# A change to a kernel

A Trainium2 kernel in raw Bass. Each change is traced through the code before it is run; then its result is given, and at the end why.

## The inputs

From the reference program:

~~~python
D_MODEL = 1024
BATCH = 1
SEQ = 512
DEPTH = 2
GRID_W = 64
CTX_LEN = 256
N_MIXERS = 3
BLOCK = 128
ROPE_BASE = 10000.0
RMS_EPS = 1e-6
N_MOD = 6
A_HEADS = 8
A_KV_HEADS = 2
A_GROUP = A_HEADS // A_KV_HEADS
A_HEAD_DIM = D_MODEL // A_HEADS
A_WINDOW = 128
A_SCALE = A_HEAD_DIM ** -0.5
A_QKV = (A_HEADS + 2 * A_KV_HEADS) * A_HEAD_DIM
B_WIDTH = D_MODEL
B_BLOCKS = 4
B_BLOCK_W = B_WIDTH // B_BLOCKS
B_CONV_W = 4
B_CONV_PAD_L = (B_CONV_W - 1) // 2
B_LRU_C = 8.0
C_HEADS = 8
C_NOPE = 128
C_ROPE = 64
C_VDIM = 128
C_Q_RANK = D_MODEL // 2
C_KV_RANK = D_MODEL // 4
C_SCALE = (C_NOPE + C_ROPE) ** -0.5
C_IN = C_Q_RANK + C_KV_RANK + C_ROPE
FFN_HIDDEN = ((8 * D_MODEL + 3 * 256 - 1) // (3 * 256)) * 256
kernel_name = 'hybrid_dit_swa_rglru_mla_interleaved'
~~~

The reference program's inputs, by name, type and shape:

~~~text
x: float32 [1, 512, 1024]
c: float32 [1, 1024]
ctx: float32 [1, 256, 1024]
c_ctx: float32 [1024]
ada_w: float32 [2, 1024, 6144]
ada_b: float32 [2, 6144]
norm_g: float32 [2, 4, 1024]
ffn_w_gu: float32 [2, 1024, 5632]
ffn_w_down: float32 [2, 2816, 1024]
a_w_qkv: float32 [1, 1024, 1536]
a_sinks: float32 [1, 8]
a_w_o: float32 [1, 1024, 1024]
b_w_in: float32 [1, 1024, 2048]
b_conv_w: float32 [1, 4, 1024]
b_conv_b: float32 [1, 1024]
b_lam: float32 [1, 2, 1024]
b_w_a: float32 [1, 2, 4, 256, 256]
b_b_a: float32 [1, 2, 1024]
b_w_x: float32 [1, 2, 4, 256, 256]
b_b_x: float32 [1, 2, 1024]
b_w_out: float32 [1, 1024, 1024]
c_w_in: float32 [0, 1024, 832]
c_g_q: float32 [0, 512]
c_g_kv: float32 [0, 256]
c_w_uq: float32 [0, 512, 1536]
c_w_ukv: float32 [0, 256, 2048]
c_w_out: float32 [0, 1024, 1024]
~~~

## The kernel

This version passes the check below. Parts that the changes do not touch are left out, as marked.

~~~python
from contextlib import ExitStack
import numpy as np
import concourse.bass as bass
from concourse import mybir
F = mybir.dt.float32
R = mybir.dt.float32r
ALU = mybir.AluOpType
ACT = mybir.ActivationFunctionType
AX = mybir.AxisListType.X
P = 128
D = 1024
KT = D // P
SEQ, CTX = 512, 256
TOK = CTX + SEQ
TT = TOK // P
CT = CTX // P
HID = 2816
HT = HID // P
# ... lines 19 to 23 left out
HALF = 512
# ... lines 25 to 36 left out
RG_STREAM = (("in", 0), ("ada", 0, 0), ("ada", 0, 1), ("in", 1), ("ada", 0, 2), ("ada", 0, 3), ("in", 2), ("ada", 1, 0),
             ("in", 3), ("ada", 1, 1), ("bd", 0), ("ada", 1, 2), ("bd", 1), ("ada", 1, 3))
OUT_ORDER = [(0, 0), (0, 1), (0, 2), (1, 0), (1, 1), (1, 2), (0, 3), (1, 3)]
def plan():
    order = [(("ada", a, i), 1) for a in range(4) for i in range(4)]
    for j in range(12):
        order.append((("qkv", j), 1))
        order += [(("ada", a, i), 1) for a, i in QKV_PIECES.get(j, ())]
    order += [(("ada", a, i), 1) for u in range(6) for a, i in UNIT_PIECES[u]]
    for j in range(8):
        order.append((("o", j), 1))
        order += [(("ada", a, i), 1) for a, i in O_PIECES[j]]
    order.append((("ffn", 0), 3 * HT))
    for n in range(NBLK):
        for step in RG_STREAM:
            key = ("ada", 16 + 2 * n + step[1], step[2]) if step[0] == "ada" else (step[0], n, step[1])
            order.append((key, 1))
    order += [(("out", j), 1) for j in range(8)]
    order.append((("ffn", 1), 3 * HT))
# ... lines 56 to 60 left out
ORDER, AT, CHUNKS = plan()
# ... lines 62 to 70 left out
NORMS = [(0, 0, range(0, TT)), (0, 1, range(0, TT)), (1, 0, range(0, TT)), (1, 1, range(CT, TT))]
UPDATES = [(0, 0, range(0, TT)), (0, 1, range(0, TT)), (1, 0, range(CT, TT)), (1, 1, range(CT, TT))]
# ... lines 73 to 75 left out
UPD0 = [0, 6, 12, 16]
UNITS = []
for t in range(TT):
    w0 = 0 if t < CT else max(t - 1, CT)
    nw = 0 if t < CT else min(t + 1, TT - 1) - w0 + 1
# ... lines 81 to 93 left out
ZEROED = 4
def trunk(nc, x_in, c_in, ctx_in, cctx_in, ada_w, ada_b, norm_g, w_gu, w_down, w_qkv, sinks, w_o,
          b_w_in, conv_w, conv_b, lam, w_a, b_a, w_x, b_x, b_w_out,
          rope_c, rope_s, win_mask, eye, sel, sel_c, out):
    with ExitStack() as st:
        def sem(name):
            return st.enter_context(nc.semaphore(name))
# ... lines 101 to 116 left out
        modrow = sb("mod_rows", [5, 2, HALF])
        stat = sb("stat", [P, 3, TT])
        ustat = sb("ustat", [P, 4, TT])
# ... lines 120 to 134 left out
        gate = ar("gate_rows", -40 * K, [P, 2, 2, D])
        x = ar("x", -24 * K, [P, TT, D])
        y = ar("y", 0, [P, TT, D])
        hrow = ar("h_rows", 24 * K, [P, TT, D])
        ntmp = ar("norm_tmp", 48 * K, [P, 4, HALF])
        junk = ar("square_out", 62 * K, [P, D])
        qT = ar("qT", 0, [P, HEADS, TOK])
        kT = ar("kT", 24 * K, [P, KVH, TOK])
        V = ar("V", 30 * K, [P, TT, 2 * P])
        qraw = ar("q_raw", 36 * K, [P, TT, HALF])
        qrot = ar("q_rot", 48 * K, [P, TT - CT, HALF])
        rc = ar("rope_cos", 56 * K, [P, TT - CT, P])
        rs = ar("rope_sin", 58 * K, [P, TT - CT, P])
        rtmp = ar("rope_tmp", 60 * K, [P, 2, HALF])
        S = ar("scores", 36 * K, [P, SR, 2, 5 * P])
        PT = ar("probsT", 56 * K, [P, PR, HALF])
# ... lines 151 to 164 left out
        ps = st.enter_context(nc.psum_tensor("ps", [P, 8, HALF], F))
        raw_landed = [sem(f"raw_landed{i}") for i in range(RING)]
        x_landed = [sem(f"x_landed{i}") for i in range(TT)]
        c_landed, cols_landed, rope_landed = sem("c_landed"), sem("cols_landed"), sem("rope_landed")
        gate_landed = [sem("gates0_landed"), sem("mixer_gate1_landed"), sem("ffn_gate1_landed")]
        sel_landed, att_landed = sem("sel_landed"), sem("att_landed")
        bias_landed = [sem("bias_landed0"), sem("bias_landed1")]
        w_hi, w_lo, w_used = sem("w_hi_ready"), sem("w_lo_ready"), sem("w_used")
        zeroed, start_tr, silu_done, s4_done, cols_done = (
            sem("zeroed"), sem("start_tr"), sem("silu_done"), sem("s4_done"), sem("cols_done"))
        sp_act, sp_dve = sem("sp_act"), sem("sp_dve")
# ... lines 176 to 183 stand in the diff
            sem("s_mm"), sem("s_ctx"), sem("s_win"), sem("s_max"), sem("s_neg"), sem("s_exp"),
            sem("s_den"), sem("s_inv"), sem("s_prob"))
        p_tr, p_moved, pv_mm, o_hi, o_lo = sem("p_tr"), sem("p_moved"), sem("pv_mm"), sem("o_hi"), sem("o_lo")
        y_moved, y_tile, half_ssq, half_mean = sem("y_moved"), sem("y_tile"), sem("half_ssq"), sem("half_mean")
        silu_r, prod_r, ahi_r, alo_r, down_mm, down_add = [], [], [], [], [], []
        for i in range(2):
            silu_r.append(sem(f"silu_ready{i}"))
            prod_r.append(sem(f"prod_ready{i}"))
            ahi_r.append(sem(f"act_hi_ready{i}"))
            alo_r.append(sem(f"act_lo_ready{i}"))
            down_mm.append(sem(f"down_mm{i}"))
            down_add.append(sem(f"down_added{i}"))
        in_act, conv, u_hi, u_lo = sem("in_act"), sem("conv"), sem("u_hi"), sem("u_lo")
        bd_mm, sig, decay_exp, tanh_r, a_sq, iu_r, v_r, sqrt_r, b_r, scan_r, h_r, z_r, z_hi, z_lo = (
            sem("bd_mm"), sem("sigmoid"), sem("decay_exp"), sem("tanh_r"), sem("a_sq"), sem("iu_r"),
            sem("v_r"), sem("sqrt_r"), sem("b_r"), sem("scan_r"), sem("h_r"), sem("z_r"),
# ... lines 200 to 206 stand in the diff
            s = w_gu[li].rearrange("(k p) n -> p k n", p=P)
            return s[:, :, bass.ts(q + (HT if up else 0), P)]
        def down_src(li, q):
            return w_down[li][bass.ts(q, P), :]
        block = st.enter_context(nc.Block())
        @block.sync
        def _(eng):
            def load(n, src, dst=None, v=0):
                if n >= RING:
# ... lines 216 to 220 left out
            def load_cols512(n, w, j, cc):
                load(n, w[2 * j * P:(2 * j + 2) * P, cc * HALF:(cc + 1) * HALF].rearrange("(k p) n -> p k n", p=P), two_by)
            def eight_by(dst):
                return dst.rearrange("p (k n) -> p k n", k=KT)
            def load_ada(a, j):
                li, c = a // 12, a % 12
                load_cols512(AT["ada", a, j], ada_w[li], j, c)
# ... lines 228 to 231 left out
                eng.dma_start(modrow[4:5, a % 2, :], ada_b[li:li + 1, c * HALF:(c + 1) * HALF]).then_inc(bias_landed[a % 2], 16)
            def load_gate_gain(li, m, v):
                g = norm_g[li, 2 * m + 1:2 * m + 2, :].to_broadcast((P, D))
                eng.dma_start(gate[:, v, m, :], g).then_inc(gate_landed[li + li * m], 16)
            def load_ffn(li):
                b = AT["ffn", li]
# ... lines 238 to 249 left out
                down(b + 64, HT - 2)
            eng.dma_start(stage_c[0:8, :], c_in.rearrange("a (t p) -> (a t) p", p=P)).then_inc(c_landed, 16)
            eng.dma_start(stage_c[8:16, :], cctx_in.rearrange("(t p) -> t p", p=P)).then_inc(c_landed, 16)
            eng.dma_start(ident[:, :], eye).then_inc(c_landed, 16)
            gate_loads = [(0, m, v) for m in range(2) for v in range(2)]
            for key, count in ORDER:
                n = AT[key]
                if key[0] == "ada":
                    a, j = key[1:]
                    if a == 4 and j == 0:
# ... lines 260 to 267 stand in the diff
                        eng.dma_start(selb[:, :, :], sel).then_inc(sel_landed, 16)
                        eng.dma_start(selc[:, :], sel_c).then_inc(sel_landed, 16)
                elif key[0] == "qkv":
                    load_cols512(n, w_qkv[0], key[1] % 4, key[1] // 4)
                    if key[1] == 0:
                        eng.dma_start(rc[:, :, :], rope_c).then_inc(rope_landed, 16)
                        eng.dma_start(rs[:, :, :], rope_s).then_inc(rope_landed, 16)
                        eng.dma_start(mask[:, :], win_mask).then_inc(att_landed, 16)
                        eng.dma_start(snk[:, :], sinks[0:1, :].to_broadcast((P, HEADS))).then_inc(att_landed, 16)
                elif key[0] == "o":
                    load_cols512(n, w_o[0], key[1] % 4, key[1] // 4)
                elif key[0] == "out":
                    load_cols512(n, b_w_out[0], OUT_ORDER[key[1]][1], OUT_ORDER[key[1]][0])
                elif key[0] == "in":
# ... lines 282 to 284 left out
                elif key[0] == "bd":
# ... lines 286 to 288 left out
                    for g, w in enumerate((w_a, w_x)):
# ... lines 290 to 292 left out
            for i, t in enumerate(range(CT, TT)):
                wait_x(eng, 3, i)
                eng.dma_start(out[0, (t - CT) * P:(t - CT + 1) * P, :], x[:, t, :]).then_inc(out_sent, 16)
            eng.wait_ge(out_sent, 16 * (TT - CT))
        @block.scalar
        def _(eng):
# ... lines 299 to 305 left out
            def splits_to(end):
                while done[0] < min(end, CHUNKS):
                    split(done[0])
                    done[0] += 1
            def ada_row(a):
                n = AT["ada", a, 3]
                splits_to(n + 3)
                eng.wait_ge(w_used, n + 1)
                if a >= 2:
                    eng.wait_ge(ada_out, a - 1)
                eng.activation(modrow[0:4, a % 2, :], ps[0:4, ada_banks(a)[0], :], ACT.Copy).then_inc(row_moved, 1)
            def square(src, dst, signal, number):
                if last_square:
                    eng.wait_ge(*last_square[-1])
                w = src.shape[-1]
                eng.activation(junk[:, 0:w], src, ACT.Square, accum_out=dst).then_inc(signal, 1)
                last_square.append((signal, number + 1))
            def norm_square(k, i):
# ... lines 324 to 326 left out
                else:
                    wait_x(eng, k - 1, i)
                square(x[:, t, :], stat[:, 0, t:t + 1], n_ssq, NORM_ROW0[k] + i)
            def norm_row(k, i):
                t = NORMS[k][2][i]
                eng.wait_ge(n_rstd, NORM_ROW0[k] + i + 1)
                if k == 2 and i == 0:
                    eng.wait_ge(w_used, AT["ffn", 0] + 3 * HT)
                eng.activation(hrow[:, t, :], x[:, t, :], ACT.Copy, scale=stat[:, 2, t:t + 1]).then_inc(n_row, 1)
# ... lines 336 to 342 stand in the diff
                name, seen = ("o", 0) if k == 0 else ("out", 2 * TT)
                if half:
                    if i < n - 1:
                        eng.wait_ge(y_tile, (0 if k == 0 else TT - 1) + i + 1)
                    else:
                        eng.wait_ge(w_used, AT[name, 7] + 1)
                bank = i if k == 0 else 4 * half + i
                eng.activation(y[:, t, half * HALF:(half + 1) * HALF], ps[:, bank, :], ACT.Copy).then_inc(y_moved, 1)
# ... lines 351 to 361 stand in the diff
                seq = NORM_TR0[k]
                for t0, t1 in NORM_GRP[k]:
                    v = 1 if t0 == 0 else 0
                    for ct in range(KT):
                        eng.wait_ge(n_tr, seq + 1)
                        if seq >= 4:
                            eng.wait_ge(n_lo, seq - 3)
                        eng.activation(ntmp[:, seq % 4, 0:(t1 - t0) * P], ps[:, seq % 8, 0:(t1 - t0) * P], ACT.Identity,
# ... lines 370 to 378 stand in the diff
                        norm_square(kn, i - 2)
                    if kn is not None and 0 <= i - 3 < n:
                        norm_row(kn, i - 3)
            def ffn(li):
                b = AT["ffn", li]
                hw = 384 if li == 0 else HALF
                w = TOK if li == 0 else SEQ
                def gated(n0, q, t, v):
                    eng.wait_ge(w_used, n0 + 2 + 2 * t + v * 12)
                    if not isinstance(q, int) or q >= 2:
                        eng.wait_ge(alo_r[li], q - 1)
                    if li == 0:
                        g, o = ps[:, 4 * t:4 * t + 2, 0:hw], sg[:, t, 0:w].rearrange("p (h w) -> p h w", h=2)
                    else:
                        g, o = ps[:, 4 * t, 0:hw], sg[:, t, 0:w]
                    eng.activation(o, g, ACT.Silu).then_inc(silu_r[li], 1)
                    eng.wait_ge(prod_r[li], q + 1)
                def gated_hi(q, t, par):
                    eng.activation(ahi[:, par, t, 0:w], sg[:, t, 0:w], ACT.Copy).then_inc(ahi_r[li], 1)
                def step(n0, i, par, v):
                    for k in range(1, 5):
                        split(n0 + k, v)
                    gated(n0, 2 * i, 0, v)
                    gated_hi(2 * i, 0, par)
                    split(n0 + 5, v)
                    split(n0 + 6, v)
                    gated(n0, 2 * i + 1, 1, v)
                    gated_hi(2 * i + 1, 1, par)
                splits_to(b + 5)
                gated(b, 0, 0, 0)
                gated_hi(0, 0, 0)
                gated(b, 1, 1, 0)
                gated_hi(1, 1, 0)
                with eng.Fori(0, 5) as v:
                    for s in range(2):
                        step(b + 4 + 6 * s, 1 + s + 2 * v, (1 + s) % 2, v)
                done[0] = b + 65
                splits_to(b + 66)
# ... lines 417 to 423 left out
            for t in range(TT):
                src = ctx_in[0, t * P:(t + 1) * P, :] if t < CT else x_in[0, (t - CT) * P:(t - CT + 1) * P, :]
                eng.dma_start(x[:, t, :], src).then_inc(x_landed[t], 16)
            for a in range(4):
                ada_row(a)
# ... lines 429 to 432 left out
            def qkv_move(cc):
# ... lines 434 to 439 left out
                for t in range(TT):
                    w = HALF if cc < 2 else 2 * P
                    eng.activation(qraw[:, t, 0:w], ps[:, t, 0:w], ACT.Copy).then_inc(qkv_moved, 1)
                    if cc == 2:
                        eng.activation(V[:, t, :], ps[:, t, w:HALF], ACT.Copy).then_inc(qkv_moved, 1)
            def qk_move(cc):
                nh = 4 if cc < 2 else 2
                for t in range(TT):
# ... lines 448 to 452 left out
            for j in range(12):
# ... lines 454 to 456 left out
                for a, i in QKV_PIECES.get(j, ()):
                    if i == 3:
                        ada_row(a)
# ... lines 460 to 488 left out
            for un, (t, g, h0, w0, nw) in enumerate(UNITS):
# ... lines 490 to 497 left out
                eng.activation(hi[:, h0:h0 + 2, t * P:(t + 1) * P],
                               ps[:, 7, 0:2 * P].rearrange("p (h q) -> p h q", h=2), ACT.Copy).then_inc(o_hi, 1)
                for a, i in UNIT_PIECES.get(un, ()):
                    splits_to(AT["ada", a, i] + 2)
                    if i == 3:
                        ada_row(a)
            splits_to(AT["o", 0] + 3)
            for j in range(8):
                n = AT["o", j]
# ... lines 507 to 520 stand in the diff
                for ct in tiles:
                    eng.wait_ge(z_r, ct + 1)
                    eng.activation(hi[:, ct, CTX:TOK], z[:, ct, :], ACT.Copy).then_inc(z_hi, 1)
            def conv_start(n, j):
                q, k = 2 * n + j, 2 - 2 * j
                eng.wait_ge(w_used, AT["in", n, j] + 1)
                if n:
                    eng.wait_ge(iu_r, 4 * n)
                    eng.wait_ge(u_lo, 2 * n)
                w1, cb = cols[:, C_CW + 8 + q:C_CW + 9 + q], cols[:, C_CB + q:C_CB + q + 1]
# ... lines 531 to 540 left out
            def sigmoids(n, d):
# ... lines 542 to 546 left out
                for m in range(2):
                    for g, (dst, col) in enumerate(((rr, C_BA), (ii, C_BX))):
# ... lines 549 to 572 left out
            for n in range(NBLK):
# ... lines 574 to 582 left out
                ada_row(16 + 2 * n)
# ... lines 584 to 600 left out
                ada_row(17 + 2 * n)
                decays(n, 0)
            splits_to(AT["out", 0] + 4)
            decays(NBLK - 1, 1)
            splits_to(AT["out", 0] + 5)
            roots(NBLK - 1)
            for j in range(8):
                n = AT["out", j]
                splits_to(n + 3)
                if j == 3:
# ... lines 611 to 617 stand in the diff
            update_norm(3, None, lambda i: eng.wait_ge(down_add[1], 8 * (HT // 2 - 1) + 2 * i + 2 + ZEROED))
        @block.vector
        def _(eng):
            done = [0]
            def split(n, v=0):
                eng.wait_ge(w_hi, n + 1 + v * 12)
                s = n % RING
                eng.tensor_tensor(wlo[:, s, :], raw[:, s, :], whi[:, s, :].bitcast(F), ALU.subtract).then_inc(w_lo, 1)
            def splits_to(end):
                while done[0] < min(end, CHUNKS):
                    split(done[0])
                    done[0] += 1
            def ada_finish(a):
                li, c = a // 12, a % 12
                m, half = c // 2, c % 2
                eng.wait_ge(ada_out, a + 1)
                if m in (2, 5):
                    gm = m // 3
                    eng.wait_ge(gate_landed[li + li * gm], 64 if li == 0 else 16)
                    for v in range(2 if li == 0 else 1):
                        g = gate[:, v, gm, half * HALF:(half + 1) * HALF]
                        ins = eng.tensor_tensor(g, ps[:, ada_banks(a)[1 - v], :], g, ALU.mult)
                    ins.then_inc(ada_done, 1)
                    return
                idx = m if m < 2 else m - 1
                for v in range(2):
                    src = ps[:, ada_banks(a)[1], 0:8].rearrange("p (t v) -> p v t", v=2)[:, v, :]
                    dst = mod[:, li, idx, 4 * half:4 * half + 4, v]
                    if idx % 2 == 0:
                        ins = eng.tensor_copy(dst, src)
                    else:
                        g0 = C_G + 8 * (2 * li + idx // 2) + 4 * half
                        ins = eng.scalar_tensor_tensor(dst, src, 1.0, cols[:, g0:g0 + 4], ALU.add, ALU.mult)
                ins.then_inc(ada_done, 1)
            def mean(t, src, ssq, number, signal):
                eng.wait_ge(ssq, number + 1)
                eng.tensor_scalar(src[:, 1, t:t + 1], src[:, 0, t:t + 1], 1.0 / D, EPS, ALU.mult, ALU.add).then_inc(signal, 1)
            def update_scale(k, i):
                li, m, tiles = UPDATES[k]
                t = tiles[i]
# ... lines 658 to 676 stand in the diff
                                                     ustat[:, 3, t:t + 1], ALU.mult, ALU.add).then_inc(u_mean, 1)
                        else:
                            mean(tiles[i], ustat, u_ssq, UPD0[ku] + i, u_mean)
                    if 0 <= i - 1 < n:
# ... lines 681 to 690 stand in the diff
                def lo_part(s, t0, t1, ct):
                    eng.wait_ge(n_hi, s + 1)
                    eng.tensor_tensor(lo[:, ct, t0 * P:t1 * P], ntmp[:, s % 4, 0:(t1 - t0) * P],
                                      hi[:, ct, t0 * P:t1 * P].bitcast(F), ALU.subtract).then_inc(n_lo, 1)
                for i, (t0, t1, ct) in enumerate(todo):
                    eng.wait_ge(n_tmp, seq + i + 1)
                    eng.tensor_copy(hi[:, ct, t0 * P:t1 * P], ntmp[:, (seq + i) % 4, 0:(t1 - t0) * P]).then_inc(n_hi, 1)
                    if i:
                        lo_part(seq + i - 1, *todo[i - 1])
                lo_part(seq + len(todo) - 1, *todo[-1])
            def ffn(li):
                b = AT["ffn", li]
                hw = 384 if li == 0 else HALF
                w = TOK if li == 0 else SEQ
                tiles = UPDATES[2 * li + 1][2]
                nd = 2 * len(tiles)
                def product(q, t, par):
                    eng.wait_ge(silu_r[li], q + 1)
                    if li == 0:
                        s, up = sg[:, t, 0:w].rearrange("p (h w) -> p h w", h=2), ps[:, 4 * t + 2:4 * t + 4, 0:hw]
                    else:
                        s, up = sg[:, t, 0:w], ps[:, 4 * t + 2, 0:hw]
                    eng.tensor_tensor(s, s, up, ALU.mult).then_inc(prod_r[li], 1)
                    eng.wait_ge(ahi_r[li], q + 1)
                    eng.tensor_tensor(alo[:, par, t, 0:w], sg[:, t, 0:w], ahi[:, par, t, 0:w].bitcast(F),
                                      ALU.subtract).then_inc(alo_r[li], 1)
                def down_adds(j, last_chunk, v, outputs=range(nd)):
                    for o in outputs:
                        if o < nd - 1:
                            eng.wait_ge(down_mm[li], (nd - 1) * j + o + 1)
                        else:
                            eng.wait_ge(w_used, last_chunk + 1 + v * 12)
                        to = y[:, tiles[o // 2], (o % 2) * HALF:(o % 2 + 1) * HALF]
                        eng.tensor_tensor(to, ps[:, o % 4, :], to, ALU.add).then_inc(down_add[li], 1)
                def step(n0, i, par, v):
                    for k in range(1, 5):
                        split(n0 + k, v)
                    product(2 * i, 0, par)
                    split(n0 + 5, v)
                    split(n0 + 6, v)
                    product(2 * i + 1, 1, par)
                    down_adds(i - 1, n0 + 5, v)
                splits_to(b + 5)
                product(0, 0, 0)
                product(1, 1, 0)
                eng.wait_ge(down_add[li], ZEROED)
                with eng.Fori(0, 5) as v:
                    for s in range(2):
                        step(b + 4 + 6 * s, 1 + s + 2 * v, (1 + s) % 2, v)
                done[0] = b + 65
                splits_to(b + 66)
                return lambda i: down_adds(HT // 2 - 1, b + 65, 0, (2 * i, 2 * i + 1))
# ... lines 743 to 752 left out
            for a in range(4):
                splits_to(AT["ada", a, 3] + 3)
# ... lines 755 to 757 left out
                if a:
                    ada_finish(a - 1)
            ada_finish(3)
            norm_split(0)
            def rope(cc, last):
# ... lines 763 to 765 left out
                for i in range(TT - CT):
# ... lines 767 to 783 left out
            for j in range(12):
                splits_to(AT["qkv", j] + 3)
                if j in QKV_RESULT:
                    ada_finish(QKV_RESULT[j])
# ... lines 788 to 799 left out
            chain(eng.tensor_scalar(sp[:, 2, :], sp[:, 1, :], 2.0, None, ALU.add))
# ... lines 801 to 803 left out
            chain(eng.tensor_scalar(sp[:, 3, :], sp[:, 2, :], 2.0 / 17, 2.0 / 15, ALU.mult, ALU.add))
            for k in range(13, 0, -2):
                chain(eng.tensor_tensor(sp[:, 3, :], sp[:, 3, :], sp[:, 2, :], ALU.mult))
                chain(eng.tensor_scalar(sp[:, 3, :], sp[:, 3, :], 2.0 / k, None, ALU.add))
            chain(eng.tensor_tensor(sp[:, 3, :], sp[:, 3, :], sp[:, 1, :], ALU.mult))
            chain(eng.tensor_scalar(sp[:, 4, :], lamc, -1.0, 0.0, ALU.mult, ALU.max))
            chain(eng.tensor_tensor(sp[:, 4, :], sp[:, 4, :], sp[:, 3, :], ALU.add))
# ... lines 811 to 815 left out
            def maxima(u):
# ... lines 817 to 819 left out
                if nw:
# ... lines 821 to 825 left out
                    eng.tensor_tensor(S[:, b, :, CTX:CTX + w], ps[:, k:k + 2, 0:w], mk, ALU.add).then_inc(s_win, 1)
# ... lines 827 to 833 left out
                eng.tensor_tensor(ses[:, b, :], snk[:, h0:h0 + 2], snm[:, b, :], ALU.add).then_inc(s_neg, 1)
            def normalise(u):
# ... lines 836 to 838 left out
                eng.tensor_tensor(ssum[:, b, :], ssum[:, b, :], ses[:, b, :], ALU.add).then_inc(s_den, 1)
# ... lines 840 to 847 left out
            for un, (t, g, h0, w0, nw) in enumerate(UNITS):
                if un + 1 < NU:
                    normalise(un + 1)
                if un in UNIT_RESULT:
                    ada_finish(UNIT_RESULT[un])
                if un + 2 < NU:
                    maxima(un + 2)
                eng.wait_ge(o_hi, un + 1)
                eng.tensor_tensor(lo[:, h0:h0 + 2, t * P:(t + 1) * P], ps[:, 7, 0:2 * P].rearrange("p (h q) -> p h q", h=2),
                                  hi[:, h0:h0 + 2, t * P:(t + 1) * P].bitcast(F), ALU.subtract).then_inc(o_lo, 1)
                for a, i in UNIT_PIECES.get(un, ()):
                    splits_to(AT["ada", a, i] + 2)
            for j in range(8):
# ... lines 861 to 872 stand in the diff
                for ct in tiles:
                    eng.wait_ge(z_hi, ct + 1)
                    eng.tensor_tensor(lo[:, ct, CTX:TOK], z[:, ct, :], hi[:, ct, CTX:TOK].bitcast(F),
                                      ALU.subtract).then_inc(z_lo, 1)
            def taps(n, j):
                q = 2 * n + j
                k0 = 12 * n + 6 * j
                step = 0
                for k, dt in ((0, -1), (2, 1), (3, 2)):
                    wk = cols[:, C_CW + 8 * k + q:C_CW + 8 * k + q + 1]
                    for s, (t0, t1, src) in enumerate(((0, CTX, ps[:, 2 - 2 * j, 0:CTX]), (CTX, TOK, ps[:, 3 - 2 * j, :]))):
# ... lines 884 to 889 left out
                        eng.scalar_tensor_tensor(u[:, j, t0 + a:t0 + e], src[:, a + dt:e + dt], wk,
                                                 u[:, j, t0 + a:t0 + e], ALU.mult, ALU.add).then_inc(conv, 1)
                        step += 1
            def inputs(n, d):
                for m in range(2):
# ... lines 895 to 897 left out
                    eng.scalar_tensor_tensor(rr[d][:, m, :], a2[m][:, :], 1.0, rr[d][:, m, :],
                                             ALU.add, ALU.mult).then_inc(v_r, 1)
            def scans(n, d):
                a, b, h = aa[d], rr[d], ii[d]
                for m in range(2):
# ... lines 903 to 907 left out
                    if d == 0:
                        eng.tensor_tensor_scan(h[:, m, 0:CTX], a[:, m, 0:CTX], b[:, m, 0:CTX], 0.0,
                                               ALU.mult, ALU.add).then_inc(scan_r, 1)
# ... lines 911 to 913 left out
                        eng.tensor_tensor_scan(hsum[:, m, :], a[:, m, CTX:TOK], b[:, m, CTX:TOK],
                                               h[:, m, CTX - 1:CTX], ALU.mult, ALU.add).then_inc(scan_r, 1)
                    else:
                        eng.tensor_tensor_scan(h[:, m, 0:CTX][:, ::-1], a[:, m, 0:CTX][:, ::-1],
                                               b[:, m, 0:CTX][:, ::-1], 0.0, ALU.mult, ALU.add).then_inc(scan_r, 1)
                        eng.wait_ge(scan_r, 2 * s + 1)
                        eng.tensor_tensor_scan(h[:, m, CTX:TOK][:, ::-1], a[:, m, CTX:TOK][:, ::-1],
                                               b[:, m, CTX:TOK][:, ::-1], h[:, m, 0:1],
                                               ALU.mult, ALU.add).then_inc(scan_r, 1)
# ... lines 923 to 925 left out
            for n in range(NBLK):
# ... lines 927 to 930 left out
                if n:
                    ada_finish(15 + 2 * n)
# ... lines 933 to 941 left out
                ada_finish(16 + 2 * n)
# ... lines 943 to 951 left out
                inputs(n, 0)
            splits_to(AT["out", 0] + 4)
            ada_finish(23)
            inputs(NBLK - 1, 1)
            splits_to(AT["out", 0] + 5)
            scans(NBLK - 1, 0)
            splits_to(AT["out", 0] + 6)
            scans(NBLK - 1, 1)
            for j in range(8):
# ... lines 961 to 967 stand in the diff
        @block.gpsimd
        def _(eng):
            def rstd(src, t, means, number, signal):
                eng.wait_ge(means, number + 1)
                eng.tensor_tensor(src[:, 2, t:t + 1], src[:, 1, t:t + 1], mhalf[:, :], ALU.pow).then_inc(signal, 1)
            def update_norm(ku, kn):
                li, m, tiles = UPDATES[ku]
                n = len(tiles)
# ... lines 976 to 985 stand in the diff
            eng.memset(mhalf[:, :], -0.5).then_inc(zeroed, 1)
            eng.wait_ge(zeroed, 2)
            for i in range(TT):
                rstd(stat, i, n_mean, i, n_rstd)
                eng.wait_ge(n_rstd, i + 1)
                eng.tensor_scalar(hrow[:, i, :], x[:, i, :], stat[:, 2, i:i + 1], None, ALU.mult).then_inc(n_row, 1)
            for cc in range(3):
                w = HALF if cc < 2 else 2 * P
                for i in range(TT - CT):
                    r = 4 * cc + i
# ... lines 996 to 1002 stand in the diff
            for n in range(NBLK):
                for e in (2 * n, 2 * n + 1):
                    for m in range(2):
                        d = e % 2
                        eng.wait_ge(sig, 4 * e + 2 * m + 2)
                        eng.tensor_tensor(ii[d][:, m, :], ii[d][:, m, :], u[:, m, :], ALU.mult).then_inc(iu_r, 1)
                for m in range(2):
                    eng.wait_ge(scan_r, 8 * n + 4 + 2 * m + 2)
                    eng.tensor_tensor(hsum[:, m, :], hsum[:, m, :], ii[1][:, m, CTX:TOK], ALU.add).then_inc(h_r, 1)
                    eng.wait_ge(h_r, 2 * n + m + 1)
# ... lines 1013 to 1019 stand in the diff
        @block.tensor
        def _(eng):
            def mm3(to, a_hi, a_lo, b_hi, b_lo, start, stop):
                eng.matmul(to, a_hi, b_hi, start=start, stop=False)
                eng.matmul(to, a_hi, b_lo, start=False, stop=False)
                return eng.matmul(to, a_lo, b_hi, start=False, stop=stop)
            def ready(n, v=0):
                eng.wait_ge(w_lo, n + 1 + v * 12)
            def ada_piece(a, j):
                acc, n = ada_banks(a)[0], AT["ada", a, j]
                if j == 0 and a in (5, 6, 11, 12):
                    eng.wait_ge(ada_done, a)
                elif j == 0 and a >= 2:
                    eng.wait_ge(row_moved, a if a >= 4 else a - 1)
                ready(n)
                for kk in range(2):
                    k = 2 * j + kk
                    for part in (whi, wlo):
                        ins = eng.matmul(ps[:, acc, :], s4[:, k, :], part[:, n % RING, kk * HALF:(kk + 1) * HALF],
# ... lines 1039 to 1052 left out
                        ins = eng.matmul(ps[:, res, 2 * t:2 * t + 2], modrow[:, a % 2, t * P:(t + 1) * P], selc[:, :],
                                         start=True, stop=True)
                ins.then_inc(ada_out, 1)
            def norm_transposes(k):
                rows, seq = NORM_ROW0[k], NORM_TR0[k]
                for t0, t1 in NORM_GRP[k]:
                    rows += t1 - t0
                    eng.wait_ge(n_row, rows)
                    if k == 2 and t0 == 0:
                        eng.wait_ge(down_add[0], 12 * (HT // 2) + ZEROED)
# ... lines 1063 to 1068 stand in the diff
                        ins.then_inc(n_tr, 1)
                        seq += 1
                return seq - KT
            def last_chunk(n, tiles, bank, pair):
                for i, t in enumerate(tiles):
                    for kk in range(2):
                        k, w, tok = 2 * pair + kk, slice(kk * HALF, (kk + 1) * HALF), slice(t * P, (t + 1) * P)
                        ins = mm3(ps[:, bank(i), :], hi[:, k, tok], lo[:, k, tok], whi[:, n % RING, w], wlo[:, n % RING, w],
                                  k == 0, k == KT - 1)
                    ins.then_inc(y_tile if i < len(tiles) - 1 else w_used, 1)
            def token_major(name, tiles, acc, bank, mid=lambda: None):
                for j in acc:
                    n = AT[name, j]
                    ready(n)
                    if name == "o" and j == 7:
                        last_chunk(n, tiles, lambda i: i, 3)
                        return
                    for kk in range(2):
# ... lines 1087 to 1089 left out
                        for i, t in enumerate(tiles):
                            bank_no = bank(j, i)
                            h_hi, h_lo = hi[:, k, t * P:(t + 1) * P], lo[:, k, t * P:(t + 1) * P]
                            w = slice(kk * HALF, (kk + 1) * HALF)
# ... lines 1094 to 1098 left out
            def channel_major(n, parts, col0=0, v=0, kts=range(KT), src=None, norm_seq=None):
                src_hi, src_lo = src if src else (hi, lo)
                for i, k in enumerate(kts):
# ... lines 1102 to 1108 left out
            def ffn(li, norm_seq):
                b = AT["ffn", li]
                tiles = UPDATES[2 * li + 1][2]
                nd = 2 * len(tiles)
                cuts = [(0, 384), (384, 768)] if li == 0 else [(CTX, TOK)]
                def up(n0, i, t, v, first):
                    for s in range(2):
                        n = n0 + 2 * t + s
                        ready(n, v)
                        if s == 0 and not first:
                            if t == 0:
                                eng.wait_ge(down_add[li], nd * (i - 1) + ZEROED - (4 - len(cuts)))
# ... lines 1121 to 1123 left out
                        if s == 1 and t == 0 and not first:
                            eng.wait_ge(down_add[li], nd * (i - 1) + ZEROED)
                        parts = [(ps[:, 4 * t + 2 * s + k, 0:c1 - c0], slice(c0, c1)) for k, (c0, c1) in enumerate(cuts)]
# ... lines 1127 to 1129 left out
                def down(n, j, par, v):
                    ready(n + 1, v)
                    eng.wait_ge(alo_r[li], 2 * j + 2)
                    if not isinstance(j, int) or j < HT // 2 - 1:
                        eng.wait_ge(prod_r[li], 2 * j + 3)
                    for o in range(nd):
                        if o >= 4:
                            eng.wait_ge(down_add[li], nd * j + o - 3 + ZEROED)
                        tk = slice((o // 2) * P, (o // 2 + 1) * P)
                        w = slice((o % 2) * HALF, (o % 2 + 1) * HALF)
# ... lines 1140 to 1155 left out
                eng.wait_ge(down_add[li], nd * (HT // 2 - 1) + ZEROED)
                down(b + 64, HT // 2 - 1, 0, 0)
# ... lines 1158 to 1173 left out
            def qk_transposes(cc):
                nh = 4 if cc < 2 else 2
                eng.wait_ge(ada_done, {0: 7, 1: 9, 2: 9}[cc])
                for t in range(TT):
# ... lines 1178 to 1191 left out
            for j in range(12):
                for jj, i in token_major("qkv", range(TT), [j], lambda j, i: i, result_of(QKV_RESULT, j)):
# ... lines 1194 to 1204 left out
            def scores(u):
                t, g, h0, w0, nw = UNITS[u]
                k = 3 * (u % 2)
                if u >= 2:
# ... lines 1209 to 1211 left out
                    elif nw:
# ... lines 1213 to 1229 left out
            def values(u, i):
# ... lines 1231 to 1235 left out
                for k, kt in enumerate(GRPS[u][i]):
# ... lines 1237 to 1256 left out
            for j in range(8):
                for jj, i in token_major("o", range(TT), [j], lambda j, i: i, result_of(O_RESULT, j)):
                    if jj >= 4:
                        eng.wait_ge(y_moved, i + 1)
# ... lines 1261 to 1264 left out
            ffn(0, norm_transposes(1))
            norm_seq = norm_transposes(2)
            eng.wait_ge(n_tmp, norm_seq + 4)
            def w_in_tile(n, j):
                c = AT["in", n, j]
                ready(c)
# ... lines 1271 to 1274 left out
                if j < 2:
                    parts = [(ps[:, 2 - 2 * j, 0:CTX], slice(0, CTX)), (ps[:, 3 - 2 * j, :], slice(CTX, TOK))]
                else:
                    parts = [(ps[:, 2 + j, :], slice(CTX, TOK))]
                channel_major(c, parts, norm_seq=norm_seq if n == 0 and j == 0 else None).then_inc(w_used, 1)
            def gates(n, d):
                c, e = AT["bd", n, d], 2 * n + d
                eng.wait_ge(u_lo, 2 * n + 2)
                ready(c)
                for m in range(2):
                    for g in range(2):
# ... lines 1286 to 1288 left out
                        for k in range(2):
                            at_w = (2 * g + k) * 2 * P + m * P
                            w_h, w_l = whi[:, c % RING, at_w:at_w + P], wlo[:, c % RING, at_w:at_w + P]
                            for to, tok in ((ps[:, 4 * g, 0:384], slice(0, 384)),
                                            (ps[:, 4 * g + 1, 0:384], slice(384, 768))):
                                ins = mm3(to, w_h, w_l, uhi[:, k, tok], ulo[:, k, tok], k == 0, k == 1)
                        ins.then_inc(bd_mm if 2 * m + g < 3 else w_used, 1)
            for n in range(NBLK):
                for step in RG_STREAM:
                    if step[0] == "ada":
                        ada_piece(16 + 2 * n + step[1], step[2])
                    elif step[0] == "bd":
# ... lines 1301 to 1310 left out
            for jj, (half, pair) in enumerate(OUT_ORDER):
# ... lines 1312 to 1318 left out
                ready(n)
                if jj == 7:
                    last_chunk(n, range(CT, TT), lambda i: 4 + i, 3)
                    break
                for kk in range(2):
                    k, w = 2 * pair + kk, slice(kk * HALF, (kk + 1) * HALF)
                    for i in range(4):
                        tok = slice((CT + i) * P, (CT + i + 1) * P)
# ... lines 1327 to 1329 left out
            ffn(1, norm_transposes(3))
# ... lines 1331 to 1346 left out
def kernel(**inputs):
# ... lines 1348 to 1356 left out
    args.append(nc.dram_tensor("out_latents", (1, SEQ, D), F, kind="ExternalOutput").ap())
# ... lines 1358 to 1360 left out
~~~

## The check

Each version is built for the chip and then run in the instruction-level simulator with its race detector on. The run must end, and the outputs must be finite and agree with the reference within bounds. A version can fail by a data race, a semaphore race, a deadlock, NaN or inf, wrong values, a read of memory that it has not written, or a refusal by the build. The simulator fills memory that was never written with NaN and refuses most reads of bytes that still belong to an earlier tile.

## Change 1, to the kernel above

~~~diff
--- before.py
+++ after.py
@@ -176,8 +176,8 @@
         row_moved, ada_out, ada_done, ada_step = sem("row_moved"), sem("ada_out"), sem("ada_done"), sem("ada_step")
         n_ssq, n_mean, n_rstd, n_row = sem("n_ssq"), sem("n_mean"), sem("n_rstd"), sem("n_row")
         n_tr, n_hi, n_tmp, n_lo = sem("n_tr"), sem("n_hi"), sem("n_tmp"), sem("n_lo")
-        u_ssq, u_mean, u_rstd, u_scaled, x_even, x_odd = (
-            sem("u_ssq"), sem("u_mean"), sem("u_rstd"), sem("u_scaled"), sem("x_even_added"), sem("x_odd_added"))
+        u_ssq, u_mean, u_rstd, u_scaled, x_added = (
+            sem("u_ssq"), sem("u_mean"), sem("u_rstd"), sem("u_scaled"), sem("x_added"))
         qkv_moved, rope_mul, rope_done, qk_tr, qk_moved = (
             sem("qkv_moved"), sem("rope_mul"), sem("rope_done"), sem("qk_tr"), sem("qk_moved"))
         s_mm, s_ctx, s_win, s_max, s_neg, s_exp, s_den, s_inv, s_prob = (
@@ -200,7 +200,7 @@
             sem("z_hi"), sem("z_lo"))
         out_sent = sem("out_sent")
         def wait_x(eng, k, i):
-            eng.wait_ge(x_even if i % 2 == 0 else x_odd, UPD0[k] // 2 + i // 2 + 1)
+            eng.wait_ge(x_added, UPD0[k] + i + 1)
         def landed_value(n, v=0):
             return LANDED[n] + v * (16 * 12 // RING)
         def gu_src(li, q, up):
@@ -260,8 +260,7 @@
                         for g in gate_loads:
                             load_gate_gain(*g)
                     if a in (16, 22) and j == 0:
-                        eng.wait_ge(x_even, UPD0[2] // 2)
-                        eng.wait_ge(x_odd, UPD0[2] // 2)
+                        eng.wait_ge(x_added, UPD0[2])
                         load_gate_gain(1, (a - 16) // 6, 0)
                     load_ada(a, j)
                     if a == 0 and j == 2:
@@ -336,7 +335,7 @@
             def update_square(k, i, ready):
                 t = UPDATES[k][2][i]
                 ready(i)
-                cols_left = slice(HALF, D) if k in (0, 2) else slice(0, D)
+                cols_left = slice(HALF, D) if k == 0 else slice(0, D)
                 square(y[:, t, cols_left], ustat[:, 0, t:t + 1], u_ssq, UPD0[k] + i)
             def projection_rows(k, half, i):
                 t, n = UPDATES[k][2][i], len(UPDATES[k][2])
@@ -351,11 +350,8 @@
                 eng.wait_ge(y_moved, seen + half * n + i + 1)
             def first_half(k, last):
                 eng.wait_ge(w_used, last + 1)
-                tiles = UPDATES[k][2]
-                for i in range(len(tiles)):
+                for i in range(len(UPDATES[k][2])):
                     projection_rows(k, 0, i)
-                for i, t in enumerate(tiles):
-                    square(y[:, t, 0:HALF], ustat[:, 3, t:t + 1], half_ssq, (0 if k == 0 else TT) + i)
             def norm_affine(k):
                 li, which, _ = NORMS[k]
                 eng.wait_ge(ada_done, 12 * li + (4 if which == 0 else 10))
@@ -370,9 +366,10 @@
                                        bias=mod[:, li, 2 * which, ct, v:v + 1],
                                        scale=mod[:, li, 2 * which + 1, ct, v:v + 1]).then_inc(n_tmp, 1)
                         seq += 1
-            def update_norm(ku, kn, ready):
+            def update_norm(ku, kn, ready, between=lambda i: None):
                 n = len(UPDATES[ku][2])
                 for i in range(n + 4):
+                    between(i)
                     if i < n:
                         update_square(ku, i, ready)
                     if kn is not None and 0 <= i - 2 < n:
@@ -507,14 +504,18 @@
                 splits_to(n + 3)
                 if j == 3:
                     first_half(0, n)
+                if j == 5:
+                    for i in range(TT):
+                        square(y[:, i, 0:HALF], ustat[:, 3, i:i + 1], half_ssq, i)
                 if j % 2 and j < 7:
                     ada_row(12 + j // 2)
-            update_norm(0, 1, lambda i: projection_rows(0, 1, i))
-            ada_row(15)
+            update_norm(0, 1, lambda i: projection_rows(0, 1, i),
+                        lambda i: ada_row(15) if i == 3 else splits_to(AT["ffn", 0] + 3) if i == 5 else None)
             splits_to(AT["ffn", 0] + 3)
             norm_affine(1)
             ffn(0)
-            update_norm(1, 2, lambda i: eng.wait_ge(down_add[0], 12 * (HT // 2 - 1) + 2 * i + 2 + ZEROED))
+            update_norm(1, 2, lambda i: eng.wait_ge(down_add[0], 12 * (HT // 2 - 1) + 2 * i + 2 + ZEROED),
+                        lambda i: splits_to(AT["in", 0, 0] + 3) if i == 8 else None)
             splits_to(AT["in", 0, 0] + 3)
             norm_affine(2)
             def z_hi_parts(tiles):
@@ -611,7 +612,8 @@
                     z_hi_parts(range(KT - 2, KT))
                 if j == 6:
                     first_half(2, n)
-            update_norm(2, 3, lambda i: projection_rows(2, 1, i))
+            update_norm(2, 3, lambda i: projection_rows(2, 1, i),
+                        lambda i: splits_to(AT["ffn", 1] + 3) if i == 3 else None)
             splits_to(AT["ffn", 1] + 3)
             norm_affine(3)
             ffn(1)
@@ -658,19 +660,20 @@
                 eng.wait_ge(u_rstd, UPD0[k] + i + 1)
                 eng.scalar_tensor_tensor(y[:, t, :], y[:, t, :], ustat[:, 2, t:t + 1],
                                          gate[:, 1 if t < CT else 0, m, :], ALU.mult, ALU.mult).then_inc(u_scaled, 1)
-            def update_norm(ku, kn, adds=lambda i: None):
+            def update_norm(ku, kn, adds=lambda i: None, between=lambda i: None):
                 li, m, tiles = UPDATES[ku]
                 n = len(tiles)
                 eng.wait_ge(ada_done, 12 * li + (6 if m == 0 else 12))
-                if m == 0:
-                    eng.wait_ge(half_ssq, TT if ku == 0 else TT + n)
+                if ku == 0:
+                    eng.wait_ge(half_ssq, TT)
                     eng.tensor_scalar(ustat[:, 3, tiles[0]:TT], ustat[:, 3, tiles[0]:TT], 1.0 / D, EPS,
                                       ALU.mult, ALU.add).then_inc(half_mean, 1)
-                    eng.wait_ge(half_mean, 1 + li)
+                    eng.wait_ge(half_mean, 1)
                 for i in range(n + 4):
+                    between(i)
                     if i < n:
                         adds(i)
-                        if m == 0:
+                        if ku == 0:
                             t = tiles[i]
                             eng.wait_ge(u_ssq, UPD0[ku] + i + 1)
                             eng.scalar_tensor_tensor(ustat[:, 1, t:t + 1], ustat[:, 0, t:t + 1], 1.0 / D,
@@ -681,10 +684,10 @@
                         update_scale(ku, i - 1)
                     if kn is not None and 0 <= i - 2 < n:
                         mean(tiles[i - 2], stat, n_ssq, NORM_ROW0[kn] + i - 2, n_mean)
-                    if 0 <= i - 1 < n and (i - 1) % 2:
+                    if 0 <= i - 1 < n:
                         t = tiles[i - 1]
                         eng.wait_ge(u_scaled, UPD0[ku] + i)
-                        eng.tensor_tensor(x[:, t, :], x[:, t, :], y[:, t, :], ALU.add).then_inc(x_odd, 1)
+                        eng.tensor_tensor(x[:, t, :], x[:, t, :], y[:, t, :], ALU.add).then_inc(x_added, 1)
             def norm_split(k):
                 seq = NORM_TR0[k]
                 todo = [(t0, t1, ct) for t0, t1 in NORM_GRP[k] for ct in range(KT)]
@@ -861,12 +864,11 @@
                 splits_to(AT["o", j] + 3)
                 if j in O_RESULT:
                     ada_finish(O_RESULT[j])
-            update_norm(0, 1)
-            splits_to(AT["ffn", 0] + 1)
-            ada_finish(15)
+            update_norm(0, 1, between=lambda i: splits_to(AT["ada", 15, 3] + 3) if i == 3 else
+                        ada_finish(15) if i == 4 else splits_to(AT["ffn", 0] + 3) if i == 5 else None)
             splits_to(AT["ffn", 0] + 3)
             norm_split(1)
-            update_norm(1, 2, ffn(0))
+            update_norm(1, 2, ffn(0), lambda i: splits_to(AT["in", 0, 0] + 3) if i == 8 else None)
             splits_to(AT["in", 0, 0] + 3)
             norm_split(2)
             def z_lo_parts(tiles):
@@ -961,7 +963,7 @@
                 splits_to(AT["out", j] + 3)
                 if j == 3:
                     z_lo_parts(range(KT - 2, KT))
-            update_norm(2, 3)
+            update_norm(2, 3, between=lambda i: splits_to(AT["ffn", 1] + 3) if i == 3 else None)
             splits_to(AT["ffn", 1] + 3)
             norm_split(3)
             update_norm(3, None, ffn(1))
@@ -976,10 +978,6 @@
                 for i in range(n + 4):
                     if i < n:
                         rstd(ustat, tiles[i], u_mean, UPD0[ku] + i, u_rstd)
-                    if 0 <= i - 1 < n and (i - 1) % 2 == 0:
-                        t = tiles[i - 1]
-                        eng.wait_ge(u_scaled, UPD0[ku] + i)
-                        eng.tensor_tensor(x[:, t, :], x[:, t, :], y[:, t, :], ALU.add).then_inc(x_even, 1)
                     if kn is not None and 0 <= i - 2 < n:
                         rstd(stat, tiles[i - 2], n_mean, NORM_ROW0[kn] + i - 2, n_rstd)
             eng.memset(s4[:, :, :].bitcast(F), 0.0).then_inc(zeroed, 1)
@@ -996,7 +994,6 @@
                     eng.wait_ge(rope_mul, 3 * (r + 1))
                     eng.tensor_tensor(qrot[:, i, 0:w], qrot[:, i, 0:w], rtmp[:, r % 2, 0:w], ALU.add).then_inc(rope_done, 1)
             update_norm(0, 1)
-            wait_x(eng, 0, 4)
             wait_x(eng, 0, 5)
             eng.memset(y[:, :, :], 0.0).then_inc(down_add[0], ZEROED)
             update_norm(1, 2)
@@ -1013,7 +1010,6 @@
                     eng.wait_ge(in_act, 6 * n + 5 + m)
                     eng.tensor_tensor(z[:, 2 * n + m, :], hsum[:, m, :], z[:, 2 * n + m, :], ALU.mult).then_inc(z_r, 1)
             update_norm(2, 3)
-            wait_x(eng, 2, 2)
             wait_x(eng, 2, 3)
             eng.memset(y[:, CT:TT, :], 0.0).then_inc(down_add[1], ZEROED)
             update_norm(3, None)
@@ -1063,6 +1059,8 @@
                     for ct in range(KT):
                         if seq >= NORM_TR0[k] + 8:
                             eng.wait_ge(n_tmp, seq - 7)
+                        elif k == 1 and ct < TT:
+                            eng.wait_ge(y_moved, TT + ct + 1)
                         for t in range(t0, t1):
                             ins = eng.transpose(ps[:, seq % 8, (t - t0) * P:(t - t0 + 1) * P],
                                                 hrow[:, t, ct * P:(ct + 1) * P], ident[:, :])
~~~

### Trace

1. Hunks in order.
- Semaphores: `x_even`/`x_odd` become `x_added`; `wait_x` waits `UPD0[k] + i + 1`.
- Sync: the gate gain for layer 1 waits `x_added >= UPD0[2]`.
- Scalar `update_square`: k=2 squares all of D. `first_half` loses its squares; for k=0 they move to j==5 (`half_ssq`, `ustat[:,3]`, `junk`).
- Scalar `update_norm` gets `between`: `ada_row(15)` at i=3 and splits at 5 (update 0), splits at 8 (update 1), splits at 3 (update 2).
- Vector: half-mean only for ku==0; adds every x tile; matching `between` hooks, with `ada_finish(15)` at i=4.
- GpSimd: x adds removed; one `wait_x` remains before each memset of y.
- Tensor: for k==1, `ct < TT`, waits `y_moved >= TT + ct + 1`.

2. `x_added` numbering. `UPD0 = [0, 6, 12, 16]`. Vector adds tile i-1 for every `0 <= i-1 < n`, one increment each, so update 0 gives 1..6, update 1 gives 7..12, update 2 gives 13..16, update 3 gives 17..20. `wait_x(0,5)` is 6, `wait_x(2,3)` is 16, the output's `wait_x(3,0)` is 17. Only one engine increments, in order, so no other increment can meet a wait early.

3. The add itself: `x[:, t, :] + y[:, t, :]` has two SBUF inputs, both starting at partition 0, hence the same quadrant, clear of the Vector-engine hang the Trainium skill describes. The read-after-write on y needs a semaphore even on one engine (same page); `eng.wait_ge(u_scaled, UPD0[ku] + i)` equals tile i-1's scale number, and that closes it. The DMA of x reaches Vector through Scalar's square of norm 0 and `n_ssq`.

4. Is y still free before the GpSimd memset? `x_added >= 6` means every add has completed, and each add follows the scale, which follows `u_rstd`, `u_mean`, and `u_ssq` from Scalar's last read of that y tile. Dropping `wait_x(0,4)` loses nothing; update 2 is alike with 16.

5. Gate reload: `x_added >= 12` follows all six scales of update 1, the last readers of layer 0's gates. Ordered.

6. k=2 statistics. Scalar now squares `slice(0, D)`. The left half of y was written in `first_half`, whose `projection_rows` ends with a wait on `y_moved`; the right half is waited in `ready(i)`. Vector with ku=2 takes the `else` arm, `mean(tiles[i], ustat, u_ssq, ...)`, so `ustat[:,1]` is ssq/D + EPS, and `ustat[:,3]` is no longer read. `half_ssq` is raised 6 times and waited at TT=6; `half_mean` once, waited at 1. The values agree with both halves summed.

7. `junk` at k=2 is now 4 KiB wide from i=0, up to 66K, rather than 2 KiB. Could the upper half still hold live recurrence data? The arena lines 151–164 are left out. The first square follows `y_tile` for the first tile of out 7, after Tensor consumed the final lo parts, which follow `z_r` and the scans. Scans and gate products are therefore finished by then. `norm_square(3, 0)` writes the whole of junk in the same phase. Nothing printed contradicts it.

8. k=0 half squares at j==5: `first_half(0, n)` ran at j==3 and waited `y_moved`, so y's left half is complete. The chain in `last_square` waits on the previous `half_ssq` number. `update_norm(0)` on Vector comes later. No missing producer.

9. Update 0, deadlock by hand. Scalar i=0..2 does projections and squares, then norm_square(1,0) at i=2 waits `x_added` 1, which Vector raises at its i=1. Vector at i=2 needs `u_ssq` 3 and n_ssq for tile 0, both from Scalar's i=2. Scalar i=3 then enters `ada_row(15)`: it splits to AT(ada 15,3)+3, then waits `w_used` for that chunk. Tensor needs `w_lo`, which Vector's `splits_to(AT["o", j] + 3)` at j=7 supplies before its `update_norm`. Tensor's last "o" chunk needs nothing later from Scalar. So `row_moved` reaches 16, Tensor forms the result, and `ada_out` reaches 16 for Vector's i=4. Vector's i=3 body needs `u_ssq` 4, from Scalar's i=3 after `ada_row`. No cycle appears.
At i=5 both split to ffn0+3; the slots depend only on chunks Tensor has already passed.

10. Suspicion: Scalar used to do `ada_row(15)` after all projections, holding Tensor back from `norm_transposes(1)`. Now Tensor may get there when only `n_row` 8 is met, which Scalar raises at i=4, while projection 5 still has to read bank 5. `NORM_TR0[1]` is 16 for groups (0,2) and (2,6), so ct 0..7 write banks 0..7. The new wait for ct is `y_moved >= 6 + ct + 1`; projection_rows(0,1,ct) reads bank ct and raises exactly that number. The first trip is ct=0, waiting 7; a middle one is ct=3, waiting 10; the last is ct=5, waiting 12. ct 6 and 7 have no such reader. The second group waits `n_tmp`, raised after update_norm. That line closes banks 0..5.
Does Tensor waiting for 12 stall Scalar? Scalar's i=5 splits need only w_used from before the transposes, so no.

11. Whichever bank holds result 15 is rewritten by these transposes, while `ada_finish(15)` reads it. Lines 1261–1264, just before `norm_transposes(1)`, and `ada_banks` are left out, so the wait that orders this is unseen. The change only moves that read earlier (from after update_norm to i=4). If Tensor waits on `ada_done` there, Vector's i=4 meets it without depending on the transposes, as step 9 shows. Scalar's own read of the accumulator precedes `row_moved`.

12. modrow reuse: `ada_row(15)` waits `ada_out >= 14`, so result 13, the last user of row slot 1, has been formed.

13. Update 1, i==8 (n=6, trips 0..9). AT(in,0,0)+3 includes two pieces of ada 16, whose load waits `x_added` 12. Vector adds tile 5 at i=6, before its i=8. Scalar up to i=7 needs `x_added` 12 for norm_square(2,5), likewise satisfied. Vector's i=7 mean gets n_ssq from Scalar's i=7; then both split at 8; Scalar's norm_row(2,5) at i=8 needs the rstd from Vector's i=7 mean. Tensor's last down chunks depend on Vector's `adds` at i<=5. This progresses.

14. Update 2, i==3 (n=4). Chunks ffn1..ffn1+2 need `w_used` only up to the out chunks. Second-half sums sit in banks 4..7, apart from the first half's 0..3, so out 7 needs no later Scalar step. `norm_transposes(3)` waits all four rows; norm_row(3,3) comes at Scalar i=6, after projections 0..3 waited `y_moved`. No new guard is needed for k=3.

15. Weighing: x counting, statistics, ring splits and dependence cycles all come out consistent. The riskiest new access is the early transpose into projection banks, closed by `eng.wait_ge(y_moved, TT + ct + 1)`. Residual doubt lies in the unseen lines before `norm_transposes(1)` and in the arena. If wrong, a PSUM race would be met first. The forecast is a pass.

Verdict before the run: it passes the check (chance of passing: 83 in 100).

### Result

The version passed the check.

## Why change 1 passed

A near version failed with a data race:

~~~text
PsumBankConflict: PSUM bank conflict (core 0): PE WRITE(ps) and the earlier Activation READ(ps) both use PSUM bank 5, partitions 0-31, and nothing orders them: the earlier instruction is Activation instruction #380 and engine PE is only synchronized with Activation instructions through #378.
Prior Instruction I-1633 : ACT Activation wait:S[w_used]>=82 out=[dt.float32@y_51_set+5632:[[6144, 128], [1, 512]]] in=[dt.float32@ps_set+2560:[[4096, 128], [1, 512]], 0, 1, 0] func=ActivationFunctionType.Copy  update:S[y_moved]++1
[cut]
~~~

From that version to this one:

~~~diff
--- before.py
+++ after.py
@@ -1060,4 +1060,6 @@
                         if seq >= NORM_TR0[k] + 8:
                             eng.wait_ge(n_tmp, seq - 7)
+                        elif k == 1 and ct < TT:
+                            eng.wait_ge(y_moved, TT + ct + 1)
                         for t in range(t0, t1):
                             ins = eng.transpose(ps[:, seq % 8, (t - t0) * P:(t - t0 + 1) * P],
~~~

The risk lay in moving `ada_row(15)` to Scalar's trip i=3. It used to follow the whole of `update_norm(0, 1, ...)`, so a Tensor wait on its `row_moved` also covered every projection read. That is likely what protected the passing kernel; the lines just before `norm_transposes(1)` are left out.

After the move, the first token group needs only `n_row` 8, raised by `norm_row(1, 1)` at i=4. The read of bank 5 in `projection_rows(0, 1, 5)` comes at i=5.

The near version lacks only the two-line guard. Its message names the pair: a PE write against an Activation Copy of `ps_set+2560` (5 × 512, bank 5) into `y_51_set+5632` (5 × 1024 + 512: tile 5, right half), with `update:S[y_moved]++1`. PE was synchronized only through #378; the read is #380.

In the version that passes, `eng.wait_ge(y_moved, TT + ct + 1)` waits 7 to 12 for ct 0 to 5, exactly the count each bank's reader raises. The second group waits for `n_tmp`, which follows `update_norm`.

The rule is in the message and the Trainium skill's PSUM page: two engines on one bank and quadrant must be ordered. On the chip that page gives an error and wrong data; not run.

The trace in hindsight. The forecast was right. Step 10 decided it: it found that the moved row removes the hold on Tensor, and matched waits 7 to 12 to the projection reads of banks 0 to 5. The group bounds and start number 16 in step 10 come from left-out lines; the message's bank 5 does not fix them, since eight consecutive values of `seq % 8` reach every bank whatever the start. Ring depth in steps 9, 10 and 14, the arena in step 7, and the result-15 bank in step 11 also rest on unseen lines; the pass shows no conflict there in the simulator. The near version's message confirms step 10's hazard.

To carry over. When a step on one engine is moved ahead of PSUM reads that it used to follow, check whether another engine's wait on that step was also the only order between those reads and its next writes to the same banks, and count the replacement wait per bank.
